# A change to a kernel

A Trainium2 kernel in Tile for eight cores. Each change is traced through the code before it is run; then its result is given, and at the end why.

## The inputs

From the reference program:

~~~python
D_MODEL = 1024
BATCH = 1
SEQ = 1024
DEPTH = 2
CHUNK = 64
Q_BLOCK = 128
NORM_EPS = 1e-6
SB_HEADS = 8
SB_HEAD_DIM = 64
SB_WIDTH = SB_HEADS * SB_HEAD_DIM
POOL_WINDOWS = (2, 4, 8, 16)
POOL_GROUPS = len(POOL_WINDOWS)
POOL_WIDTH = D_MODEL - SB_WIDTH
POOL_GROUP_DIM = POOL_WIDTH // POOL_GROUPS
EVEN_IN_WIDTH = 3 * SB_WIDTH + POOL_WIDTH
EVEN_MIX_WIDTH = SB_WIDTH + POOL_WIDTH
GLA_HEADS = 4
GLA_KEY_WIDTH = D_MODEL // 2
GLA_VALUE_WIDTH = D_MODEL
GLA_KEY_DIM = GLA_KEY_WIDTH // GLA_HEADS
GLA_VALUE_DIM = GLA_VALUE_WIDTH // GLA_HEADS
GLA_GATE_RANK = 16
GLA_TAU = 16.0
ODD_IN_WIDTH = 2 * GLA_KEY_WIDTH + 2 * GLA_VALUE_WIDTH + GLA_GATE_RANK
FFN_HIDDEN = 2816
CONV_WIDTH = 3
N_EVEN = (DEPTH + 1) // 2
N_ODD = DEPTH // 2
kernel_name = "hybrid_stickbreak_pool_gla_convffn"
_drawn_inputs = setup_float32
def setup_float32(seed: int = 0) -> dict:
    key = jax.random.key(0)
    ks = jax.random.split(key, 20)
    f32 = jnp.float32
    def nrm(k, shape, scale):
        return jax.random.normal(k, shape, f32) * scale
    return {
        "x": nrm(ks[0], (BATCH, SEQ, D_MODEL), 1.0),
        "mix_norm_even": 1.0 + nrm(ks[1], (N_EVEN, D_MODEL), 0.02),
        "w_in_even": nrm(ks[2], (N_EVEN, D_MODEL, EVEN_IN_WIDTH), D_MODEL ** -0.5),
        "sb_q_gain": 1.0 + nrm(ks[3], (N_EVEN, SB_HEAD_DIM), 0.02),
        "sb_k_gain": 1.0 + nrm(ks[4], (N_EVEN, SB_HEAD_DIM), 0.02),
        "pool_w": nrm(ks[5], (N_EVEN, POOL_GROUPS, POOL_GROUP_DIM, POOL_GROUP_DIM), POOL_GROUP_DIM ** -0.5),
        "pool_scale": 1.0 + nrm(ks[6], (N_EVEN, POOL_WIDTH), 0.1),
        "w_out_even": nrm(ks[7], (N_EVEN, EVEN_MIX_WIDTH, D_MODEL), EVEN_MIX_WIDTH ** -0.5),
        "mix_norm_odd": 1.0 + nrm(ks[8], (N_ODD, D_MODEL), 0.02),
        "w_in_odd": nrm(ks[9], (N_ODD, D_MODEL, ODD_IN_WIDTH), D_MODEL ** -0.5),
        "gla_w_a2": nrm(ks[10], (N_ODD, GLA_GATE_RANK, GLA_KEY_WIDTH), GLA_GATE_RANK ** -0.5),
        "gla_b_a": nrm(ks[11], (N_ODD, GLA_KEY_WIDTH), 0.01),
        "gla_o_gain": 1.0 + nrm(ks[12], (N_ODD, GLA_VALUE_DIM), 0.02),
        "w_out_odd": nrm(ks[13], (N_ODD, GLA_VALUE_WIDTH, D_MODEL), GLA_VALUE_WIDTH ** -0.5),
        "ffn_norm": 1.0 + nrm(ks[14], (DEPTH, D_MODEL), 0.02),
        "ffn_w_up": nrm(ks[15], (DEPTH, D_MODEL, 2 * FFN_HIDDEN), D_MODEL ** -0.5),
        "ffn_conv_w": nrm(ks[16], (DEPTH, CONV_WIDTH, 2 * FFN_HIDDEN), CONV_WIDTH ** -0.5),
        "ffn_conv_b": nrm(ks[17], (DEPTH, 2 * FFN_HIDDEN), 0.01),
        "ffn_w_down": nrm(ks[18], (DEPTH, FFN_HIDDEN, D_MODEL), FFN_HIDDEN ** -0.5),
    }
def setup_float32(seed=0):
    import zlib
    import numpy as np
    out = dict(_drawn_inputs(seed))
    spreads = {}
    factors = {'mix_norm_even': 2.816,
     'sb_q_gain': 8.0,
     'sb_k_gain': 8.0,
     'mix_norm_odd': 3.473,
     'gla_b_a': 22.145,
     'gla_o_gain': 21.871,
     'ffn_norm': 2.878,
     'ffn_conv_b': 6.012}
    for name, (base, spread) in spreads.items():
        noise = np.random.default_rng([zlib.crc32(name.encode()), seed]).standard_normal(out[name].shape)
        drawn = base * np.exp(spread * noise) if base else spread * noise
        out[name] = __import__('jax').numpy.asarray(drawn.astype(out[name].dtype))
    for name, factor in factors.items():
        out[name] = (out[name] * factor).astype(out[name].dtype)
    return out
def setup_inputs():
    return {k: jnp.asarray(v).astype(jnp.bfloat16) for k, v in setup_float32(0).items()}
~~~

## The kernel

This version passes the check below.

~~~python
import contextlib
import numpy as np
import ml_dtypes
import concourse.bass as bass
import concourse.tile as tile
from concourse import mybir
from concourse.replica_groups import get_hbm_peer
BF = mybir.dt.bfloat16
F32 = mybir.dt.float32
AF = mybir.ActivationFunctionType
OP = mybir.AluOpType
GROUPS = [list(range(8))]
D = 1024
HID = 2816
NT = HID // 128
NH = NT // 2
E = mybir.EngineType
ORDERED = {E.PE, E.Activation, E.DVE, E.Pool, E.SP}
def input_shard_spec():
    return {}
def _const_table():
    p = np.arange(128)
    eye = np.eye(128)
    mask = np.where(p[None, :] >= p[:, None], -1.0e30, 0.0)
    blk = np.where((p[:, None] // 64) == (p[None, :] // 64), 1.0 / 64, 0.0)
    one_d = np.full((128, 128), 1.0 / 1024)
    one_v = np.full((128, 128), 1.0 / 256)
    same = (p[:, None] // 64) == (p[None, :] // 64)
    suf = np.where(same & (p[:, None] > p[None, :]), 1.0 / 16, 0.0)
    suf2 = np.where(p[:, None] > p[None, :], 1.0 / 16, 0.0)
    chk = np.zeros((128, 8))
    chk[:64, 0] = 1.0 / 16
    chk[64:, 1] = 1.0 / 16
    return np.concatenate([eye, mask, blk, one_d, one_v, suf, chk, suf2], axis=1).astype(ml_dtypes.bfloat16)
def _core_table():
    out = np.zeros((8, 128, 400))
    wins = (2, 4, 8, 16)
    t = np.arange(128)
    for c in range(8):
        w = wins[c // 2]
        s = np.arange(128)
        band = (s[:, None] <= t[None, :]) & (s[:, None] > t[None, :] - w)
        cnt0 = np.minimum(t + 1, w)
        out[c, :, 0:128] = band / cnt0[None, :] - np.eye(128)
        out[c, :, 128:256] = band / float(w) - np.eye(128)
        prev = (s[:, None] - 128) > (t[None, :] - w)
        out[c, :, 256:384] = prev / float(w)
        out[c, :, 384:388] = 0.0 if c == 0 else 1.0
        out[c, :, 388:396] = (np.arange(8) < c)[None, :]
    return out.astype(ml_dtypes.bfloat16)
def kernel(tc, ins, outs):
    nc = tc.nc
    out = outs[0]
    pid_p = nc.gpsimd.partition_id()
    ctab = nc.inline_tensor(_const_table(), name="ctab")
    ktab = nc.inline_tensor(_core_table(), name="ktab")
    with (
        tc.sbuf_pool(name="cst", bufs=1) as cst,
        tc.sbuf_pool(name="ring", bufs=11) as ring,
        tc.psum_pool(name="ps", bufs=8) as ps,
        tc.manual_schedule(engines=ORDERED),
    ):
        def bank(dt=F32, shape=None, nm="A"):
            return ps.tile(shape or [128, 512], dt, tag="A", name=nm)
        def zbank(nm="Z"):
            return [bank(nm=f"{nm}{i}") for i in range(2)]
        def wtile(nm):
            return ring.tile([128, 4096], BF, tag="w", name=nm)
        ident_t = cst.tile([128, 128], BF, name="ident")
        nc.sync.dma_start(out=ident_t[:], in_=ctab[:, 0:128])
        ident = ident_t[:]
        rowa = cst.tile([16, 128], BF, name="rowa")
        nc.scalar.dma_start(out=rowa[0:8, :], in_=ins["mix_norm_even"][0, :].rearrange("(k p) -> k p", p=128))
        nc.scalar.dma_start(out=rowa[8:9, 0:64], in_=ins["sb_q_gain"][:, :])
        nc.scalar.dma_start(out=rowa[8:9, 64:128], in_=ins["sb_k_gain"][:, :])
        ctb = cst.tile([128, 776], BF, name="ctb")
        def warm(n, w=128):
            wb = bank(nm="warm")
            for _ in range(n):
                nc.tensor.matmul(wb[:, 0:w], lhsT=zt[:, 0:128], rhs=zt[:, 0:w], start=True, stop=True)
        mixT = cst.tile([128, 8, 132], BF, name="mixT")
        mixR = cst.tile([128, 8, 132], BF, name="mixR")
        Li = cst.tile([128, 8, 130], BF, name="Li")
        Si = cst.tile([128, 8, 128], BF, name="Si")
        outer = contextlib.ExitStack()
        cc = outer.enter_context(tc.collective(replica_groups=GROUPS, shared_outs=[mixR[:], Li[:], Si[:]], sems=3))
        def alltoall(i, dst, src):
            inc = cc.remote_dma_broadcast_einops(dst, src, remote_sem=cc.sems[i], rearrange="R p S f -> S p R f")
            cc.wait_inc(cc.sems[i], inc, acquire=[dst])
        wcomb = cst.tile([128, 8, D], BF, name="wcomb", tag="wcomb")
        kt = cst.tile([128, 400], BF, name="kt")
        xo = cst.tile([128, 8, 132], BF, name="xo")
        hm = cst.tile([128, 12], F32, name="hm")
        rows = cst.tile([32, 128], BF, name="rows")
        cmask = ctb[:, 0:128]
        blk64 = ctb[:, 128:256]
        ones_d = ctb[:, 256:384]
        ones_v = ctb[:, 384:512]
        sufm = ctb[:, 512:640]
        chk = ctb[:, 640:642]
        sufm2 = ctb[:, 648:776]
        cvec = [cst.tile([128, 176], F32, name=f"cv{l}") for l in range(2)]
        vec = cst.tile([128, 26], F32, name="vec")
        g_odd, g_ffn, o_gain = vec[:, 0:8], [vec[:, 8:16], vec[:, 16:24]], vec[:, 24:26]
        wo_in = ins["w_in_odd"][0]
        wa = cst.tile([128, 8, 16], BF, name="wa")
        wa2 = cst.tile([17, 512], BF, name="wa2")
        zt = cst.tile([128, 512], BF, name="zt")
        eps = cst.tile([128, 1], F32, name="eps")
        psc = cst.tile([128, 1], F32, name="psc")
        wus, wds0, wds1 = {}, {}, {}
        def gate(w, src):
            nc.gpsimd.tensor_copy(w[0:1, 0:1], src)
        def up_load(c, after=None):
            wu = wtile(f"wu0_{c}")
            v = wu[:].rearrange("p (k s c) -> p k s c", k=8, s=2)
            for s in range(2):
                if after is not None:
                    gate(v[:, 0, s, :], after)
                nc.sync.dma_start(out=v[:, :, s, :], in_=ins["ffn_w_up"][0, :, s * HID + c * 256:s * HID + (c + 1) * 256].rearrange("(k p) c -> p k c", p=128))
            wus[0, c] = v
        def up_load1(c, after=None):
            wu = wtile(f"wu1_{c}")
            n = min(256, NH * 128 - c * 256)
            v = wu[:].rearrange("p (k s c) -> p k s c", k=8, s=2)
            for s in range(2):
                if after is not None:
                    gate(v[:, 0, s, :], after)
                nc.sync.dma_start(out=v[:, :, s, 0:n], in_=ins["ffn_w_up"][1, :, bass.ds(par_s * (NH * 128) + (s * HID + c * 256), n)].rearrange("(k p) c -> p k c", p=128))
            wus[1, c] = v
        def wd_load0(c, after=None):
            wd = wtile(f"wd0_{c}")
            r = min(4, NT - 4 * c)
            wds0[c] = wd[:].rearrange("p (t d) -> p t d", t=4)
            if after is not None:
                gate(wds0[c][:, 0, :], after)
            nc.sync.dma_start(out=wds0[c][:, 0:r, :], in_=ins["ffn_w_down"][0, c * 512:c * 512 + r * 128, :].rearrange("(t p) d -> p t d", p=128))
        def wd_load1(c, after=None):
            wd = wtile(f"wd1_{c}")
            r = min(4, NH - 4 * c)
            wds1[c] = wd[:].rearrange("p (t d) -> p t d", t=4)
            if after is not None:
                gate(wds1[c][:, 0, :], after)
            nc.sync.dma_start(out=wds1[c][:, 0:r, :], in_=ins["ffn_w_down"][1, bass.ds(par_s * (NH * 128) + c * 512, r * 128), :].rearrange("(t p) d -> p t d", p=128))
        def in_load(c0, nm):
            wt = wtile(nm)
            v = wt[:].rearrange("p (k c) -> p k c", k=8)
            nc.sync.dma_start(out=v, in_=wo_in[:, c0:c0 + 512].rearrange("(k p) c -> p k c", p=128))
            return v
        def out_load(j):
            wt = wtile(f"wo{j}")
            v = wt[:].rearrange("p (t d) -> p t d", t=4)
            nc.sync.dma_start(out=v, in_=ins["w_out_odd"][0, j * 512:(j + 1) * 512, :].rearrange("(t p) d -> p t d", p=128))
            return v
        with (
            tc.sbuf_pool(name="early", bufs=1) as ep,
            tc.sbuf_pool(name="early2", bufs=2) as ep2,
        ):
            xTp = ep.tile([128, 8, 1028], BF, name="xTp")
            nc.vector.memset(xTp[:, :, 0:4], 0.0)
            xT = [xTp[:, :, 4 + h * 512:4 + (h + 1) * 512] for h in range(2)]
            ssq = ep.tile([128, 8], F32, name="ssq")
            wsl = ep.tile([128, 8, 320], BF, name="wsl")
            pw = ep.tile([128, 64], BF, name="pw")
            psb = ep.tile([128, 1], BF, name="psb")
            cr = [ep.tile([88, 2, 128], BF, name=f"cr{l}") for l in range(2)]
            xw = [wtile(f"xw{i}")[:].rearrange("p (b d) -> p b d", b=4) for i in range(2)]
            xt = [xw[i // 2][:, (i % 2) * 2:(i % 2) * 2 + 2, :] for i in range(4)]
            xts = [xt[i // 2][:, i % 2, :] for i in range(8)]
            def x_load(i):
                nc.sync.dma_start(out=xt[i], in_=ins["x"][0, i * 256:(i + 1) * 256, :].rearrange("(b p) d -> p b d", p=128))
            x_load(0)
            x_load(1)
            nc.vector.memset(zt[:], 0.0)
            nc.vector.memset(eps[:], 1e-6)
            nc.vector.memset(mixT[:, 0, 0:4], 0.0)
            win = ins["w_in_even"][0, :, :].rearrange("(k p) c -> p k c", p=128)
            for s in range(2):
                nc.gpsimd.dma_start(out=wsl[:, :, s * 64:s * 64 + 64], in_=win[:, :, bass.ds(pid_p * 64 + s * 512, 64)])
            for i in range(2, 4):
                nc.gpsimd.memset(xt[i][0:1, 0, 0:2], 0.0)
                x_load(i)
            nc.gpsimd.dma_start(out=wsl[:, :, 128:192], in_=win[:, :, bass.ds(pid_p * 64 + 1024, 64)])
            grp = pid_p // 2
            par_p = pid_p % 2
            nc.gpsimd.dma_start(out=wsl[:, :, 192:320], in_=win[:, :, bass.ds(grp * 128 + 1536, 128)])
            nc.gpsimd.dma_start(out=kt[:], in_=ktab[bass.ds(pid_p, 1), :, :].rearrange("o p f -> p (o f)"))
            nc.gpsimd.memset(wcomb[0:1, 0, 0:2], 0.0)
            nc.gpsimd.memset(wcomb[64:65, 0, 0:2], 0.0)
            nc.sync.dma_start(out=ctb[:], in_=ctab[:, 128:904])
            we = ins["w_out_even"]
            def wcomb_load(s):
                nc.sync.dma_start(out=wcomb[s * 64:(s + 1) * 64, :, :], in_=we[0, s * 512:(s + 1) * 512, :].rearrange("(r p) d -> p r d", p=64))
            def cr_load(l):
                nc.sync.dma_start(out=cr[l][:, 0, :], in_=ins["ffn_conv_w"][l, 0:2, :].rearrange("j (t p) -> (j t) p", p=128))
                nc.sync.dma_start(out=cr[l][0:44, 1, :], in_=ins["ffn_conv_w"][l, 2, :].rearrange("(t p) -> t p", p=128))
                nc.sync.dma_start(out=cr[l][44:88, 1, :], in_=ins["ffn_conv_b"][l, :].rearrange("(t p) -> t p", p=128))
            wcomb_load(0)
            par_s = nc.sync.partition_id() % 2
            nc.sync.dma_start(out=rows[0:8, :], in_=ins["mix_norm_odd"][0, :].rearrange("(k p) -> k p", p=128))
            nc.sync.dma_start(out=rows[8:24, :], in_=ins["ffn_norm"][:, :].rearrange("l (k p) -> (l k) p", p=128))
            nc.sync.dma_start(out=rows[24:26, :], in_=ins["gla_o_gain"][0, :].rearrange("(k p) -> k p", p=128))
            wcomb_load(1)
            cr_load(0)
            up_load(0)
            cr_load(1)
            wd_load0(0)
            nc.sync.dma_start(out=wa[:], in_=wo_in[:, 3072:3088].rearrange("(k p) c -> p k c", p=128))
            nc.sync.dma_start(out=wa2[0:16, :], in_=ins["gla_w_a2"][0])
            nc.sync.dma_start(out=wa2[16:17, :], in_=ins["gla_b_a"][:, :])
            up_load(1)
            up_load(2)
            wd_load0(1)
            up_load(3)
            up_load(4)
            nc.gpsimd.dma_start(out=pw[:], in_=ins["pool_w"][0, bass.ds(grp, 1), :, bass.ds(pid_p % 2 * 64, 64)].rearrange("g c e -> c (g e)"))
            nc.gpsimd.dma_start(out=psb[64:128, :], in_=ins["pool_scale"][0:1, bass.ds(pid_p * 64, 64)].rearrange("o c -> c o"))
            warm(7, 512)
            nc.scalar.preload_act_table_set("natural_log_exp_and_others")
            def square(i):
                junk = ep2.tile([128, D], BF, name="junk", tag="w", bufs=3)
                nc.scalar.activation(junk[:], xts[i], AF.Square, accum_out=ssq[:, i:i + 1])
            def trans(i, on_act=False):
                tp = bank(BF, [128, 8, 128], "tp")
                for k in range(8):
                    nc.tensor.transpose(tp[:, k, :], xts[i][:, k * 128:(k + 1) * 128], ident)
                dst = xT[i // 4][:, :, (i % 4) * 128:(i % 4) * 128 + 128]
                if on_act:
                    nc.scalar.copy(dst, tp[:])
                else:
                    nc.vector.tensor_copy(dst, tp[:])
            vea = ep.tile([128, 9], F32, name="vea")
            g_even, qk_gain = vea[:, 0:8], vea[:, 8:9]
            prod = ep.tile([128, 8, 128], F32, name="prod")
            whi = ep.tile([128, 8, 128], BF, name="whi")
            wlo = ep.tile([128, 8, 128], BF, name="wlo")
            wvx = ep.tile([128, 8, 128], BF, name="wvx")
            trans(0)
            square(0)
            trans(1, True)
            vps = bank(BF, [128, 1024], "vps")
            nc.tensor.transpose(vps[:, 0:9], rowa[0:9, :], ident[0:9, 0:9])
            nc.vector.tensor_copy(vea[:], vps[:, 0:9])
            trans(2)
            square(1)
            trans(3, True)
            warm(6, 512)
            g_b = g_even.unsqueeze(2)
            for k in (0, 4):
                nc.vector.tensor_tensor(whi[:, k:k + 4, :], wsl[:, k:k + 4, 0:128], g_b[:, k:k + 4].to_broadcast([128, 4, 128]), OP.mult)
            nc.vector.tensor_tensor(prod[:], wsl[:, :, 0:128], g_b.to_broadcast([128, 8, 128]), OP.mult)
            nc.vector.tensor_tensor(wlo[:], prod[:], whi[:], OP.subtract)
            square(2)
            square(3)
            fs, ws, wTs = {}, {}, {}
            Qs = [ep.tile([128, 512], BF, name=f"Qs{h}") for h in range(2)]
            KK = [ep.tile([128, 512], BF, name=f"KK{h}") for h in range(2)]
            Kl = [ep.tile([64, 512], BF, name=f"Kl{h}") for h in range(2)]
            vx = [ep.tile([128, 128], BF, name=f"vx{i}") for i in range(8)]
            mx = ep.tile([128, 8], F32, name="mx")
            mxe = ep.tile([128, 8], BF, name="mxe")
            rx = ep.tile([128, 8], F32, name="rx")
            def stats(h):
                cs = slice(h * 4, h * 4 + 4)
                nc.vector.tensor_scalar(mx[:, cs], ssq[:, cs], 1.0 / 1024, 1e-6, OP.mult, OP.add)
                nc.vector.tensor_scalar(mxe[:, cs], mx[:, cs], 1e-6, None, OP.mult)
                nc.scalar.activation(rx[:, cs], mx[:, cs], AF.Ln)
                nc.scalar.activation(rx[:, cs], rx[:, cs], AF.Exp, scale=-0.5)
            qks = {}
            def qk_mm(h, half):
                if half == 0:
                    qks[h] = bank(nm="qk")
                qk = qks[h]
                for k in range(8):
                    nc.tensor.matmul(qk[:], lhsT=(whi, wlo)[half][:, k, :], rhs=xT[h][:, k, :], start=(half == 0 and k == 0), stop=(half == 1 and k == 7))
                if half == 1:
                    sq = ep2.tile([128, 512], BF, name="sq")
                    nc.scalar.activation(sq[:], qk[:], AF.Square)
                    return qk, sq
            def qk_ms(h, sq):
                ms = bank(nm="ms")
                nc.tensor.matmul(ms[:], lhsT=blk64, rhs=sq[:], start=True, stop=False)
                for j in range(4):
                    i = h * 4 + j
                    nc.tensor.matmul(ms[:, j * 128:(j + 1) * 128], lhsT=mxe[:, i:i + 1].to_broadcast([128, 128]),
                                     rhs=ident, start=False, stop=(j == 3))
                return ms
            def qk_norm(h, qk, ms):
                rs = ep2.tile([128, 512], F32, name="rs")
                nc.scalar.activation(rs[:], ms[:], AF.Ln)
                nc.scalar.activation(rs[:], rs[:], AF.Exp, scale=-0.5)
                n = ep2.tile([128, 512], F32, name="n")
                nc.vector.scalar_tensor_tensor(n[:], qk[:], qk_gain, rs[:], OP.mult, OP.mult)
                nc.vector.tensor_copy(Qs[h][0:64, :], n[0:64, :])
                nc.scalar.activation(KK[h][0:64, :], n[64:128, :], AF.Copy)
                nc.vector.tensor_copy(KK[h][64:128, :], n[64:128, :])
                nc.vector.tensor_tensor(Qs[h][64:128, :], n[0:64, :], Qs[h][0:64, :], OP.subtract)
                nc.vector.tensor_tensor(Kl[h][:], n[64:128, :], KK[h][64:128, :], OP.subtract)
            def vx_mm(i):
                vp = bank(nm="vp")
                for k in range(8):
                    nc.tensor.matmul(vp[:, 0:128], lhsT=xT[i // 4][:, k, (i % 4) * 128:(i % 4) * 128 + 128], rhs=wvx[:, k, :],
                                     start=(k == 0), stop=(k == 7))
                if i < 2:
                    nc.vector.tensor_scalar(vx[i][:], vp[:, 0:128], rx[:, i:i + 1], None, OP.mult)
                else:
                    nc.scalar.activation(vx[i][:], vp[:, 0:128], AF.Copy, scale=rx[:, i:i + 1])
            def att_z(i):
                n = (i + 1) * 128
                q = Qs[i // 4]
                qs = slice((i % 4) * 128, (i % 4) * 128 + 128)
                f = ep2.tile([128, 1024], F32, name="f")
                fs[i] = f
                for b0 in range(0, n, 512):
                    b1 = min(b0 + 512, n)
                    last = b1 == n
                    kb = b0 // 512
                    z = bank(nm="z")
                    m = b1 - b0
                    nc.tensor.matmul(z[:, 0:m], lhsT=q[:, qs], rhs=KK[kb][:, 0:m], start=True, stop=False)
                    nc.tensor.matmul(z[:, 0:m], lhsT=q[0:64, qs], rhs=Kl[kb][:, 0:m], start=False, stop=not last)
                    if last:
                        nc.tensor.matmul(z[:, m - 128:m], lhsT=ident, rhs=cmask, start=False, stop=True)
                    nc.scalar.activation(f[:, b0:b1], z[:, 0:m], AF.Sigmoid, scale=-0.125)
            def att_s(i):
                n = (i + 1) * 128
                f = fs[i]
                P = ep2.tile([128, 1025], F32, name="P")
                nc.vector.memset(P[:, n:n + 1], 1.0)
                nc.vector.tensor_tensor_scan(P[:, 0:n][:, ::-1], f[:, 0:n][:, ::-1], f[:, 0:n][:, ::-1], 1.0, OP.mult, OP.bypass)
                w = ep2.tile([128, 1024], BF, name="w", tag="w", bufs=3)
                (nc.vector if i in (0, 1, 4) else nc.gpsimd).tensor_tensor(w[:, 0:n], P[:, 1:n + 1], P[:, 0:n], OP.subtract)
                ws[i] = w
            def att_t(i):
                w = ws[i]
                wp = bank(BF, [128, 8, 128], "wp")
                for j in range(i + 1):
                    nc.tensor.transpose(wp[:, j, :], w[:, j * 128:(j + 1) * 128], ident)
                wT = ep2.tile([128, 8, 128], BF, name="wT")
                nc.scalar.activation(wT[:, 0:i + 1, :], wp[:, 0:i + 1, :], AF.Copy)
                wTs[i] = wT
            def att_v(i):
                wT = wTs[i]
                op = bank(nm="op")
                for j in range(i + 1):
                    nc.tensor.matmul(op[0:64, 0:128], lhsT=vx[j][:, 0:64], rhs=wT[:, j, :], start=(j == 0), stop=(j == i))
                cp = nc.vector.tensor_copy if i < 4 else nc.scalar.copy
                cp(mixT[0:64, i, 4:132], op[0:64, 0:128])
                if i < 7:
                    cp(mixT[0:64, i + 1, 0:4], op[0:64, 124:128])
            def pool(h):
                pl = bank(nm="pl")
                for j in range(4):
                    i = h * 4 + j
                    bsel = kt[:, 0:128] if i == 0 else kt[:, 128:256]
                    reg = pl[64:128, j * 128:(j + 1) * 128]
                    nc.tensor.matmul(reg, lhsT=vx[i][:, 64:128], rhs=bsel, start=True, stop=(i == 0))
                    if i > 0:
                        nc.tensor.matmul(reg, lhsT=vx[i - 1][:, 64:128], rhs=kt[:, 256:384], start=False, stop=True)
                plv = pl[64:128, :].rearrange("p (j t) -> p j t", j=4)
                nc.scalar.activation(mixT[64:128, h * 4:h * 4 + 4, 4:132], plv, AF.Copy, scale=psc[64:128, :])
                m = 4 - h
                nc.scalar.activation(mixT[64:128, h * 4 + 1:h * 4 + 1 + m, 0:4], plv[:, 0:m, 124:128], AF.Copy, scale=psc[64:128, :])
            def aux_vecs():
                vps = bank(BF, [128, 1024], "vps")
                nc.tensor.transpose(vps[:, 0:26], rows[0:26, :], ident[0:26, 0:26])
                nc.vector.tensor_copy(vec[:], vps[:, 0:26])
                for l in range(2):
                    cp = bank(BF, [128, 1024], "cp")
                    nc.tensor.transpose(cp[:, 0:88], cr[l][:, 0, :], ident[0:88, 0:88])
                    nc.tensor.transpose(cp[:, 88:176], cr[l][:, 1, :], ident[0:88, 0:88])
                    nc.vector.tensor_copy(cvec[l][:], cp[:, 0:176])
            stats(0)
            qk_mm(0, 0)
            trans(4)
            trans(5)
            square(4)
            square(5)
            qk0, sq0 = qk_mm(0, 1)
            trans(6)
            trans(7)
            square(6)
            square(7)
            nc.vector.tensor_tensor(wvx[:, :, 0:64], wsl[:, :, 128:192], g_b.to_broadcast([128, 8, 64]), OP.mult)
            wxp = bank(BF, [128, 8, 128], "wxp")
            for k in range(8):
                nc.tensor.transpose(wxp[:, k, :], wsl[:, k, 192:320], ident)
            wxT = ep2.tile([128, 8, 128], BF, name="wxT", tag="w", bufs=3)
            nc.vector.tensor_copy(wxT[:], wxp[:])
            stats(1)
            nc.vector.tensor_copy(psc[64:128, :], psb[64:128, :])
            nc.vector.tensor_copy(hm[:], kt[:, 384:396])
            nc.gpsimd.tensor_copy(xo[:], xTp[:, :, bass.ds(pid_p * 128, 132)])
            ms0 = qk_ms(0, sq0)
            qk_mm(1, 0)
            wpp = bank(nm="wpp")
            for k in range(8):
                nc.tensor.matmul(wpp[:, k * 64:(k + 1) * 64], lhsT=wxT[:, k, :], rhs=pw[:], start=True, stop=True)
            nc.vector.tensor_tensor(wvx[:, :, 64:128], wpp[:].rearrange("p (k c) -> p k c", k=8), g_b.to_broadcast([128, 8, 64]), OP.mult)
            qk_norm(0, qk0, ms0)
            qk1, sq1 = qk_mm(1, 1)
            vx_mm(0)
            ms1 = qk_ms(1, sq1)
            vx_mm(1)
            qk_norm(1, qk1, ms1)
            nc.scalar.preload_act_table_set("sigmoid_and_others")
            att_z(3)
            vx_mm(2)
            att_s(3)
            att_z(2)
            vx_mm(3)
            att_s(2)
            vx_mm(4)
            vx_mm(5)
            att_z(7)
            att_s(7)
            vx_mm(6)
            vx_mm(7)
            att_z(6)
            att_t(3)
            pool(0)
            att_s(6)
            att_v(3)
            att_t(2)
            att_z(5)
            pool(1)
            att_v(2)
            att_s(5)
            order = [7, 6, 5, 4, 1, 0]
            for n in range(3, 9):
                if n < 6:
                    att_z(order[n])
                att_t(order[n - 3])
                if n < 6:
                    att_s(order[n])
                if n >= 4:
                    att_v(order[n - 4])
                if n == 5:
                    aux_vecs()
            nc.scalar.preload_act_table_set("natural_log_exp_and_others")
            att_v(0)
        alltoall(0, mixR[:], mixT[:])
        wd_load0(2, mixR[0:1, 0, 0:1])
        for c in range(5, 11):
            up_load(c)
            if c % 2 == 0:
                wd_load0(c // 2)
        with tc.sbuf_pool(name="late", bufs=1) as lp, tc.sbuf_pool(name="late2", bufs=3) as lp2:
            LNEXP, SILU = "natural_log_exp_and_others", "silu_and_others"
            def norm_h(xg, n, sqs, nm, pad0=0, pad=0, h=None):
                ms = bank(nm="msn")
                for m in range(8):
                    if m == 6:
                        warm(pad0)
                    nc.tensor.matmul(ms[:, 0:n], lhsT=ones_d, rhs=sqs[:, m, :], start=(m == 0), stop=(m == 7))
                warm(pad)
                rs = lp.tile([128, n], F32, name=f"rs_{nm}", tag="rsn")
                nc.scalar.activation(rs[:], ms[:, 0:n], AF.Ln, bias=eps[:, 0:1])
                nc.scalar.activation(rs[:], rs[:], AF.Exp, scale=-0.5)
                if h is None:
                    h = lp.tile([128, 8, n], BF, name=f"h_{nm}", tag="hn")
                for m in (0, 2, 4):
                    nc.vector.tensor_tensor(h[:, m:m + 2, :], xg[:, m:m + 2, :], rs[:].unsqueeze(1).to_broadcast([128, 2, n]), OP.mult)
                for m in (6, 7):
                    nc.gpsimd.tensor_tensor(h[:, m, :], xg[:, m, :], rs[:], OP.mult)
                return h
            def gain_mult(xg, x, gain):
                for m in range(8):
                    (nc.gpsimd if m >= 6 else nc.vector).tensor_scalar(xg[:, m, :], x[:, m, :], gain[:, m:m + 1], None, OP.mult)
            def ffn(h, n, act_of, down):
                m = n - 2
                cv = cvec[0]
                ys = {}
                def tap(t, s, j):
                    ch = s * NT + t
                    u, y = ys[t, s]
                    nc.vector.scalar_tensor_tensor(y[:], u[:, j:j + m], cv[:, j * 44 + ch:j * 44 + ch + 1], y[:], OP.mult, OP.add)
                def up(t, s):
                    u = bank(nm="u")
                    for k in range(8):
                        nc.tensor.matmul(u[:, 0:n], lhsT=wus[0, t // 2][:, k, s, (t % 2) * 128:(t % 2) * 128 + 128], rhs=h[:, k, :], start=(k == 0), stop=(k == 7))
                    ch = s * NT + t
                    y = lp2.tile([128, m], F32, name=f"y{s}")
                    nc.scalar.activation(y[:], u[:, 2:n], AF.Identity, scale=cv[:, 88 + ch:89 + ch], bias=cv[:, 132 + ch:133 + ch])
                    ys[t, s] = (u, y)
                    tap(t, s, 1)
                def finish(t):
                    sa = lp2.tile([128, m], F32, name="sa")
                    nc.scalar.activation(sa[:], ys[t, 0][1][:], AF.Silu)
                    nc.gpsimd.tensor_tensor(act_of(t), sa[:], ys[t, 1][1][:], OP.mult)
                for t in range(NT):
                    up(t, 0)
                    if t >= 1:
                        tap(t - 1, 1, 0)
                        finish(t - 1)
                    up(t, 1)
                    tap(t, 0, 0)
                    down(t)
                tap(NT - 1, 1, 0)
                finish(NT - 1)
            x1 = lp.tile([128, 8, 132], F32, name="x1", tag="x1")
            sq1 = lp.tile([128, 8, 132], BF, name="sq1", tag="sq")
            xg = lp.tile([128, 8, 132], F32, name="xg0", tag="xg")
            xz = [zbank("xA"), zbank("xB")]
            def xreg(m, n):
                return xz[m // 4][(m // 2) % 2][:, (m % 2) * n:(m % 2) * n + n]
            def xpair(q, n):
                return xz[q // 2][q % 2][:, 0:2 * n].rearrange("p (a b) -> p a b", a=2)
            warm(20)
            for m in range(8):
                ms = slice(m * 128, (m + 1) * 128)
                for r in range(8):
                    nc.tensor.matmul(xreg(m, 132), lhsT=wcomb[:, r, ms], rhs=mixR[:, r, :], start=(r == 0 and m % 2 == 0), stop=(r == 7 and m % 2 == 1))
            for q in range(4):
                qs = slice(2 * q, 2 * q + 2)
                nc.vector.tensor_tensor(x1[:, qs, :], xpair(q, 132), xo[:, qs, :], OP.add)
                nc.scalar.activation(sq1[:, qs, :], x1[:, qs, :], AF.Square)
            gain_mult(xg, x1, g_ffn[0])
            h0 = norm_h(xg, 132, sq1, "f0", 8, 12)
            nc.scalar.preload_act_table_set(SILU)
            ya = [zbank("ya"), zbank("yb")]
            for q in range(4):
                nc.tensor.matmul(ya[q // 2][q % 2][:, 0:260], lhsT=zt[:, 0:128], rhs=zt[:, 0:260], start=True, stop=False)
            def yslice(m):
                return ya[m // 4][(m // 2) % 2][:, (m % 2) * 130:(m % 2) * 130 + 130]
            acts0 = {}
            def act0(t):
                acts0[t] = lp2.tile([128, 130], BF, name="act", tag="act", bufs=6)
                return acts0[t][:]
            def down0(t, ms=range(8)):
                for m in ms:
                    nc.tensor.matmul(yslice(m), lhsT=wds0[t // 4][:, t % 4, m * 128:(m + 1) * 128], rhs=acts0[t][:], start=False, stop=(t == NT - 1 and m % 2 == 1))
            wk = in_load(512, "wk")
            wv0 = in_load(1024, "wv0")
            wv1 = in_load(1536, "wv1")
            wq = in_load(0, "wq")
            wr = [in_load(2048 + j * 512, f"wr{j}") for j in range(2)]
            wos = [out_load(j) for j in range(2)]
            ffn(h0, 132, act0, lambda t: down0(t - 3) if t >= 3 else None)
            down0(NT - 3)
            for m in range(0, 8, 2):
                for t in (NT - 2, NT - 1):
                    down0(t, (m, m + 1))
            nc.scalar.preload_act_table_set(LNEXP)
            x2 = lp.tile([128, 8, 130], F32, name="x2")
            sq2 = lp.tile([128, 8, 130], BF, name="sq2", tag="sq")
            xg = lp.tile([128, 8, 130], F32, name="xg1", tag="xg")
            for q in range(4):
                qs = slice(2 * q, 2 * q + 2)
                nc.vector.tensor_tensor(x2[:, qs, :], ya[q // 2][q % 2][:, 0:260].rearrange("p (a b) -> p a b", a=2), x1[:, qs, 2:132], OP.add)
                nc.scalar.activation(sq2[:, qs, :], x2[:, qs, :], AF.Square)
            gain_mult(xg, x2, g_odd)
            h1 = norm_h(xg, 130, sq2, "m1", 8, 24)
            def proj_tok(w, p, ks):
                for k in ks:
                    nc.tensor.matmul(p[:], lhsT=h1[:, k, 2:130], rhs=w[:, k, :], start=(k == 0), stop=(k == 7))
            def proj_ch(w, t, nm):
                p = bank(nm=nm)
                for k in range(8):
                    nc.tensor.matmul(p[:, 0:130], lhsT=w[:, k, t * 128:(t + 1) * 128], rhs=h1[:, k, :], start=(k == 0), stop=(k == 7))
                return p
            aT = lp.tile([17, 128], BF, name="aT")
            nc.gpsimd.memset(aT[:], 1.0)
            ap_ = bank(nm="ap")
            for k in range(8):
                nc.tensor.matmul(ap_[0:16, 0:128], lhsT=wa[:, k, :], rhs=h1[:, k, 2:130], start=(k == 0), stop=(k == 7))
            nc.vector.tensor_copy(aT[0:16, :], ap_[0:16, 0:128])
            kp = bank(nm="kp")
            proj_tok(wk, kp, range(2))
            gp = bank(nm="gp")
            nc.tensor.matmul(gp[:], lhsT=aT[:], rhs=wa2[:], start=True, stop=True)
            proj_tok(wk, kp, range(2, 8))
            ga = lp.tile([128, 512], F32, name="ga")
            nc.scalar.activation(ga[:], gp[:], AF.Abs)
            nc.scalar.activation(ga[:], ga[:], AF.Exp, scale=-1.0)
            nc.scalar.activation(ga[:], ga[:], AF.Ln, bias=1.0)
            la = lp.tile([128, 512], BF, name="la")
            nc.vector.scalar_tensor_tensor(la[:], gp[:], 0.0, ga[:], OP.min, OP.subtract)
            vv = lp.tile([128, 1024], BF, name="vv")
            vp0 = bank(nm="vp")
            proj_tok(wv0, vp0, range(5))
            tp2 = bank(nm="tp2")
            for hd in range(4):
                nc.tensor.matmul(tp2[:, hd * 2:hd * 2 + 2], lhsT=la[:, hd * 128:(hd + 1) * 128], rhs=chk, start=True, stop=True)
            ed = lp.tile([128, 512], F32, name="ed")
            kd2 = lp.tile([128, 512], BF, name="kd2")
            dp2 = bank(nm="dp2")
            nc.tensor.matmul(dp2[:], lhsT=sufm2, rhs=la[:], start=True, stop=True)
            nc.scalar.activation(ed[:], dp2[:], AF.Exp)
            nc.vector.tensor_tensor(kd2[:], kp[:], ed[:], OP.mult)
            proj_tok(wv0, vp0, range(5, 8))
            nc.scalar.activation(vv[:, 0:512], vp0[:], AF.Copy)
            dec = lp.tile([128, 4, 2], F32, name="dec")
            nc.scalar.activation(dec[:], tp2[:, 0:8].rearrange("p (h c) -> p h c", c=2), AF.Exp)
            Lo = lp.tile([128, 8, 130], BF, name="Lo")
            Lp = zbank("Lp")
            def state(p):
                for hd in (2 * p, 2 * p + 1):
                    nc.tensor.matmul(Lp[p][:, (hd % 2) * 256:(hd % 2) * 256 + 256], lhsT=kd2[:, hd * 128:(hd + 1) * 128],
                                     rhs=vv[:, hd * 256:(hd + 1) * 256], start=True, stop=True)
                nc.vector.tensor_copy(Lo[:, 4 * p:4 * p + 4, 0:128], Lp[p][:].rearrange("p (s c) -> p s c", s=4))
            vp1 = bank(nm="vp")
            proj_tok(wv1, vp1, range(4))
            state(0)
            proj_tok(wv1, vp1, range(4, 8))
            Pl = lp.tile([128, 4], F32, name="Pl")
            nc.vector.tensor_tensor(Pl[:], dec[:, :, 0], dec[:, :, 1], OP.mult)
            Pb = Pl[:].unsqueeze(2).to_broadcast([128, 4, 2])
            Phi = Lo[:, :, 128].rearrange("p (h s) -> p h s", s=2)
            nc.vector.tensor_copy(Phi, Pb)
            nc.vector.tensor_tensor(Lo[:, :, 129].rearrange("p (h s) -> p h s", s=2), Pb, Phi, OP.subtract)
            nc.scalar.activation(vv[:, 512:1024], vp1[:], AF.Copy)
            state(1)
            alltoall(1, Li[:], Lo[:])
            kd = lp.tile([64, 512], BF, name="kd")
            dp = bank(nm="dp")
            nc.tensor.matmul(dp[0:64, :], lhsT=sufm[:, 0:64], rhs=la[:], start=True, stop=True)
            nc.scalar.activation(ed[0:64, :], dp[0:64, :], AF.Exp)
            nc.vector.tensor_tensor(kd[:], kp[0:64, :], ed[0:64, :], OP.mult)
            qT = lp.tile([128, 4, 130], BF, name="qT")
            qd = lp.tile([128, 4, 130], BF, name="qd")
            for hd in range(4):
                qp = proj_ch(wq, hd, "qp")
                nc.scalar.activation(qT[:, hd, :], qp[:, 0:130], AF.Copy, scale=128.0 ** -0.5)
            nc.gpsimd.tensor_copy(qd[:, :, 0:2], qT[:, :, 0:2])
            nc.vector.tensor_tensor(qd[:, :, 2:66], qT[:, :, 2:66], dec[:, :, 0:1].to_broadcast([128, 4, 64]), OP.mult)
            nc.vector.tensor_tensor(qd[:, :, 66:130], qT[:, :, 66:130], Pl[:].unsqueeze(2).to_broadcast([128, 4, 64]), OP.mult)
            kv = zbank("kv")
            for hd in range(4):
                nc.tensor.matmul(kv[hd // 2][:, (hd % 2) * 256:(hd % 2) * 256 + 256], lhsT=kd[:, hd * 128:(hd + 1) * 128],
                                 rhs=vv[0:64, hd * 256:(hd + 1) * 256], start=True, stop=True)
            Sx = lp.tile([128, 8, 128], F32, name="Sx")
            So = lp.tile([128, 8, 128], BF, name="So")
            kv0 = lp.tile([128, 4, 256], BF, name="kv0s")
            nc.vector.memset(So[:, 0, :], 0.0)
            Pr = lp.tile([128, 8], F32, name="Pr")
            nc.vector.tensor_tensor(Pr[:], Li[:, :, 128], Li[:, :, 129], OP.add)
            nc.gpsimd.tensor_copy(So[:, 1, :], Li[:, 0, 0:128])
            for r in range(1, 7):
                prev = Li[:, 0, 0:128] if r == 1 else Sx[:, r, :]
                nc.vector.scalar_tensor_tensor(Sx[:, r + 1, :], prev, Pr[:, r:r + 1], Li[:, r, 0:128], OP.mult, OP.add)
            nc.gpsimd.tensor_copy(So[:, 2:6, :], Sx[:, 2:6, :])
            nc.vector.tensor_copy(So[:, 6:8, :], Sx[:, 6:8, :])
            for p in range(2):
                nc.scalar.copy(kv0[:, 2 * p:2 * p + 2, :], kv[p][:].rearrange("p (b c) -> p b c", c=256))
            nc.scalar.preload_act_table_set(SILU)
            alltoall(2, Si[:], So[:])
            up_load1(0, Si[0:1, 0, 0:1])
            up_load1(1)
            outer.close()
            H2 = lp.tile([128, 2, 8, 130], BF, name="H2")
            yrecv = lp.tile([128, 1024], BF, name="yrecv")
            alls = cst.tile([128, 4, 8, 256], BF, name="alls", tag="wcomb")
            allt = [alls[:, q] for q in range(4)]
            c2 = outer.enter_context(tc.collective(replica_groups=GROUPS, shared_outs=[alls[:], H2[:], yrecv[:]], sems=6))
            cv1 = lp.tile([128, 8, 1, NH], F32, name="cv1")
            nc.gpsimd.tensor_copy(cv1[:], cvec[1][:].rearrange("p (a h t) -> p a h t", a=8, h=2)[:, :, bass.ds(par_p, 1), :])
            def to_partner(dst, src, sem):
                for arm in tc.SwitchCoreId([E.Pool], n=128):
                    peer = get_hbm_peer(arm.pa)
                    inc = peer.peer_dma_mask.bit_count()
                    c2.remote_dma(dst, src, remote_sem=sem, pid=peer.peer_pid, routing_id=peer.peer_routing_id, dma_engine_mask=peer.peer_dma_mask)
                c2.wait_inc(sem, inc, acquire=[dst])
            def oslice(c):
                return oz[c // 2][:, (c % 2) * 130:(c % 2) * 130 + 130]
            sr = lp.tile([128, 8, 130], F32, name="sr")
            for c in range(8):
                rp_ = proj_ch(wr[c // 4], c % 4, "rp")
                nc.scalar.activation(sr[:, c, :], rp_[:, 0:130], AF.Silu)
            oz = [bank(nm=f"o{b}") for b in range(4)]
            for c in range(8):
                hd, vs = c // 2, slice((c % 2) * 128, (c % 2) * 128 + 128)
                nc.tensor.matmul(oslice(c)[:, 2:66], lhsT=kv0[:, hd, vs], rhs=qT[:, hd, 2:66], start=(c % 2 == 0), stop=False)
                nc.tensor.matmul(oslice(c)[:, 66:130], lhsT=Lo[:, c, 0:128], rhs=qT[:, hd, 66:130], start=False, stop=False)
            for c in range(8):
                nc.vector.tensor_scalar(sr[:, c, :], sr[:, c, :], o_gain[:, c % 2:c % 2 + 1], None, OP.mult)
            nc.scalar.preload_act_table_set(LNEXP)
            mvs = []
            sqo = lp.tile([128, 8, 130], BF, name="sqo")
            ro = lp.tile([128, 4, 130], F32, name="ro")
            mg = lp.tile([128, 8, 130], BF, name="mg")
            tg = lp.tile([128, 8, 130], F32, name="tg", tag="xg")
            def opair(b):
                return oz[b][:, 0:260].rearrange("p (a c) -> p a c", a=2)
            for c in range(8):
                nc.tensor.matmul(oslice(c)[:, 0:2], lhsT=Si[:, c, :], rhs=qd[:, c // 2, 0:2], start=False, stop=False)
                nc.tensor.matmul(oslice(c)[:, 2:130], lhsT=Si[:, c, :], rhs=qd[:, c // 2, 2:130], start=False, stop=(c % 2 == 1))
            warm(6)
            for p in range(2):
                mv = bank(nm="mo")
                mvs.append(mv)
                for b in (2 * p, 2 * p + 1):
                    nc.scalar.activation(sqo[:, 2 * b:2 * b + 2, :], opair(b), AF.Square)
                    nc.vector.tensor_tensor(tg[:, 2 * b:2 * b + 2, :], opair(b), sr[:, 2 * b:2 * b + 2, :], OP.mult)
                for b in range(2):
                    for vh in range(2):
                        nc.tensor.matmul(mv[:, b * 130:b * 130 + 130], lhsT=ones_v, rhs=sqo[:, p * 4 + b * 2 + vh, :], start=(b == 0 and vh == 0), stop=(b == 1 and vh == 1))
                warm(4 if p == 0 else 10)
            for p in range(2):
                rv = ro[:, 2 * p:2 * p + 2, :]
                nc.scalar.activation(rv, mvs[p][:, 0:260].rearrange("p (a c) -> p a c", a=2), AF.Ln, bias=eps[:, 0:1])
                nc.scalar.activation(rv, rv, AF.Exp, scale=-0.5)
            for b in range(4):
                nc.vector.tensor_tensor(mg[:, 2 * b:2 * b + 2, :], tg[:, 2 * b:2 * b + 2, :], ro[:, b:b + 1, :].to_broadcast([128, 2, 130]), OP.mult)
            x3 = lp.tile([128, 8, 130], F32, name="x3", tag="x1")
            sq3 = lp.tile([128, 8, 130], BF, name="sq3", tag="sq")
            xg = lp.tile([128, 8, 130], F32, name="xg2", tag="xg")
            xz[:] = [zbank("xA"), zbank("xB")]
            for p in range(2):
                for m in range(8):
                    for c in range(4 * p, 4 * p + 4):
                        nc.tensor.matmul(xreg(m, 130), lhsT=wos[c // 4][:, c % 4, m * 128:(m + 1) * 128], rhs=mg[:, c, :], start=(c == 0 and m % 2 == 0), stop=(c == 7 and m % 2 == 1))
            for q in range(4):
                qs = slice(2 * q, 2 * q + 2)
                nc.vector.tensor_tensor(x3[:, qs, :], xpair(q, 130), x2[:, qs, :], OP.add)
                nc.scalar.activation(sq3[:, qs, :], x3[:, qs, :], AF.Square)
            gain_mult(xg, x3, g_ffn[1])
            nc.vector.tensor_scalar(xg[:, :, 0:2], xg[:, :, 0:2], hm[:, 0:1], None, OP.mult)
            norm_h(xg, 130, sq3, "f1", 8, 20, H2[:, 0])
            nc.scalar.preload_act_table_set(SILU)
            x3h = lp.tile([128, 8, 130], BF, name="x3h")
            x3l = lp.tile([128, 8, 130], BF, name="x3l")
            to_partner(H2[:, 1], H2[:, 0], c2.sems[4])
            wd_load1(0, H2[0:1, 1, 0, 0:1])
            for c in range(2, 6):
                up_load1(c)
                if c in (3, 5):
                    wd_load1({3: 1, 5: 2}[c])
            fin = [lp.tile([128, 256], BF, name=f"fin{i}") for i in range(4)]
            acts1 = lp.tile([128, 2, NH, 128], BF, name="acts1")
            ysend = lp.tile([128, 1024], BF, name="ysend")
            ys = {}
            def tap1(un, s, j):
                t, b0, nb = un
                u, y = ys[un, s]
                nc.vector.scalar_tensor_tensor(y, u[:, :, j:j + 128], cv1[:, 2 * j + s, :, t:t + 1].squeeze(1), y, OP.mult, OP.add)
            def up1(un, s):
                t, b0, nb = un
                u = bank(nm="u")[:, 0:nb * 130].rearrange("p (b n) -> p b n", b=nb)
                for k in range(8):
                    nc.tensor.matmul(u, lhsT=wus[1, t // 2][:, k, s, (t % 2) * 128:(t % 2) * 128 + 128], rhs=H2[:, b0:b0 + nb, k, :], start=(k == 0), stop=(k == 7))
                y = lp2.tile([128, 2, 128], F32, name=f"z{s}")[:, 0:nb, :]
                nc.scalar.activation(y, u[:, :, 2:130], AF.Identity, scale=cv1[:, 4 + s, :, t:t + 1].squeeze(1), bias=cv1[:, 6 + s, :, t:t + 1].squeeze(1))
                ys[un, s] = (u, y)
                tap1(un, s, 1)
            def finish1(un, eng):
                t, b0, nb = un
                sa = lp2.tile([128, 2, 128], F32, name="sa1")[:, 0:nb, :]
                nc.scalar.activation(sa, ys[un, 0][1], AF.Silu)
                eng.tensor_tensor(acts1[:, b0:b0 + nb, t, :], sa, ys[un, 1][1], OP.mult)
            yp = []
            def down_p(t):
                if t == 0:
                    yp[:] = [bank(nm=f"yp{b}") for b in range(2)]
                for b in range(2):
                    nc.tensor.matmul(yp[b][:], lhsT=acts1[:, 1, t, :], rhs=wds1[t // 4][:, t % 4, b * 512:(b + 1) * 512], start=(t == 0), stop=(t == NH - 1))
            yo = {}
            def down_o(q, ts):
                if q not in yo:
                    yo[q] = bank(nm=f"yo{q}")
                    for m in range(2):
                        reg = yo[q][:, m * 128:(m + 1) * 128]
                        nc.tensor.matmul(reg, lhsT=x3h[:, q * 2 + m, 2:130], rhs=ident, start=(m == 0), stop=False)
                        nc.tensor.matmul(reg, lhsT=x3l[:, q * 2 + m, 2:130], rhs=ident, start=False, stop=False)
                for t in ts:
                    nc.tensor.matmul(yo[q][:, 0:256], lhsT=acts1[:, 0, t, :], rhs=wds1[t // 4][:, t % 4, q * 256:(q + 1) * 256], start=False, stop=(t == NH - 1))
            units = [(t, b, 1) for b in range(2) for t in range(3)] + [(t, 0, 2) for t in range(3, NH)]
            for i, un in enumerate(units):
                up1(un, 0)
                if i >= 1:
                    tap1(units[i - 1], 1, 0)
                    finish1(units[i - 1], nc.gpsimd)
                up1(un, 1)
                tap1(un, 0, 0)
                if 5 <= i < 9:
                    ms = slice(2 * i - 10, 2 * i - 8)
                    nc.gpsimd.tensor_copy(x3h[:, ms, :], x3[:, ms, :])
                    nc.gpsimd.tensor_tensor(x3l[:, ms, :], x3[:, ms, :], x3h[:, ms, :], OP.subtract)
                if i >= 5:
                    down_p(i - 5)
            tap1(units[-1], 1, 0)
            finish1(units[-1], nc.vector)
            down_o(0, range(NH - 2))
            down_p(NH - 2)
            down_o(1, range(2))
            down_p(NH - 1)
            nc.scalar.copy(ysend[:, 0:512], yp[0][:])
            nc.vector.tensor_copy(ysend[:, 512:1024], yp[1][:])
            to_partner(yrecv[:], ysend[:], c2.sems[5])
            down_o(0, range(NH - 2, NH))
            down_o(1, range(2, NH))
            down_o(2, range(NH))
            down_o(3, range(NH))
            for q in range(4):
                nc.vector.tensor_tensor(fin[q][:], yo[q][:, 0:256], yrecv[:, q * 256:(q + 1) * 256], OP.add)
                inc = c2.remote_dma_broadcast_einops(allt[q], fin[q][:], remote_sem=c2.sems[q], repeat="R p f -> S p R f")
                c2.wait_inc(c2.sems[q], inc, acquire=[allt[q]])
                nc.sync.dma_start(out=out[0, :, q * 256:(q + 1) * 256].rearrange("(r p) d -> p r d", p=128), in_=allt[q])
            outer.close()
~~~

## The check

Each version is built for the chip and then run in the instruction-level simulator with its race detector on. The run must end, and the outputs must be finite and agree with the reference within bounds. A version can fail by a data race, a semaphore race, a deadlock, NaN or inf, wrong values, a read of memory that it has not written, or a refusal by the build. The simulator fills memory that was never written with NaN and refuses most reads of bytes that still belong to an earlier tile. Tile gives a tile its slot at its first write; tiles of one tag take their slots in the order in which the code first writes them, while other ready work may be reordered; a deadlock over slots is found when the kernel is built. The race detector takes semaphore waits and drains, with what follows from them, as order. Queue order serves between TensorE's matmuls and transposes, except in the row-tile case below; on another engine it does not order a compute instruction's write after an earlier compute instruction's read, whatever the distance. It also counts as data races, when nothing orders them, two engines on one PSUM bank and 32-partition quadrant, reads included; two matmuls from different row tiles of one tiling mode into one bank and quadrant; and two Pool instructions in which different Q7 cores both read or both write the same 16 partitions, the cores being counted from each operand's start partition. A wait on an engine's compute instruction covers its earlier compute instructions. Most reads of SBUF or PSUM bytes last written under another tensor's name are refused, padding included.

## Change 1, to the kernel above

~~~diff
--- before.py
+++ after.py
@@ -4,6 +4,7 @@
 import concourse.bass as bass
 import concourse.tile as tile
 from concourse import mybir
+from concourse.libnrt import PhysicalAddress, get_dma_mask_from_physical, logical_to_physical_core_id
 from concourse.replica_groups import get_hbm_peer
 BF = mybir.dt.bfloat16
 F32 = mybir.dt.float32
@@ -655,6 +656,16 @@
             c2 = outer.enter_context(tc.collective(replica_groups=GROUPS, shared_outs=[alls[:], H2[:], yrecv[:]], sems=6))
             cv1 = lp.tile([128, 8, 1, NH], F32, name="cv1")
             nc.gpsimd.tensor_copy(cv1[:], cvec[1][:].rearrange("p (a h t) -> p a h t", a=8, h=2)[:, :, bass.ds(par_p, 1), :])
+            def to_first(q):
+                for arm in tc.SwitchCoreId([E.Pool], n=128):
+                    r = arm.logical % 8
+                    phys = [logical_to_physical_core_id(arm.logical - r + i, node_id_4=arm.node_id_4, trn_type="TRN2") for i in range(8)]
+                    masks = [get_dma_mask_from_physical(p, phys[0]) for p in phys]
+                    if r == 0:
+                        c2.wait_inc(c2.sems[q], sum(m.bit_count() for m in masks[1:]), acquire=[allt[q]])
+                    else:
+                        pa = PhysicalAddress.from_phys(phys[0], node_id=arm.node_id_4)
+                        c2.remote_dma(allt[q][:, r, :], allt[q][:, 0, :], remote_sem=c2.sems[q], pid=pa.pnc, routing_id=pa.rid, dma_engine_mask=masks[r])
             def to_partner(dst, src, sem):
                 for arm in tc.SwitchCoreId([E.Pool], n=128):
                     peer = get_hbm_peer(arm.pa)
@@ -726,7 +737,6 @@
                 up_load1(c)
                 if c in (3, 5):
                     wd_load1({3: 1, 5: 2}[c])
-            fin = [lp.tile([128, 256], BF, name=f"fin{i}") for i in range(4)]
             acts1 = lp.tile([128, 2, NH, 128], BF, name="acts1")
             ysend = lp.tile([128, 1024], BF, name="ysend")
             ys = {}
@@ -792,8 +802,7 @@
             down_o(2, range(NH))
             down_o(3, range(NH))
             for q in range(4):
-                nc.vector.tensor_tensor(fin[q][:], yo[q][:, 0:256], yrecv[:, q * 256:(q + 1) * 256], OP.add)
-                inc = c2.remote_dma_broadcast_einops(allt[q], fin[q][:], remote_sem=c2.sems[q], repeat="R p f -> S p R f")
-                c2.wait_inc(c2.sems[q], inc, acquire=[allt[q]])
+                nc.vector.tensor_tensor(allt[q][:, 0, :], yo[q][:, 0:256], yrecv[:, q * 256:(q + 1) * 256], OP.add)
+                to_first(q)
                 nc.sync.dma_start(out=out[0, :, q * 256:(q + 1) * 256].rearrange("(r p) d -> p r d", p=128), in_=allt[q])
             outer.close()
~~~

### Trace

1. The diff by hunks.
 - Imports: three names from `concourse.libnrt` are added. No buffer is touched.
 - `to_first(q)` is added: a switch over cores on Pool, with a wait on `c2.sems[q]` in one kind of arm and a `remote_dma` from `allt[q][:, 0, :]` to `allt[q][:, r, :]` in the other.
 - `fin`, four [128, 256] BF tiles of 512 bytes per partition, is removed.
 - In the last loop, the vector add now writes `allt[q][:, 0, :]`. The eight-core broadcast and its wait go, and `to_first(q)` comes in. The store `out=out[0, :, q * 256:(q + 1) * 256]` from `allt[q]` stays as it was.

2. Imports and space. `get_hbm_peer` from `concourse.replica_groups` was already used; the new helpers' bodies are not printed. Their results are used as core ids, bit masks (`m.bit_count()`) and an address with `pnc` and `rid`, which matches the form of `peer.peer_dma_mask`, `peer.peer_pid` and `peer.peer_routing_id`. Nothing printed contradicts it. Space shrinks by 4 × 512 = 2048 bytes per partition, so no space question arises.

3. The semaphore arithmetic. On core 0, `r = 0`, and the wait is `sum(m.bit_count() for m in masks[1:])`, over seven masks. On core 1 the arm sends with `dma_engine_mask=masks[1]`, on core 4 with `masks[4]`, on core 7 with `masks[7]`. Could the count and the senders disagree? The passing code waits for `peer.peer_dma_mask.bit_count()` for one send with that mask, so a send adds one per mask bit. Seven senders add exactly the seven summands. Each q has its own semaphore, `c2.sems[0]` to `c2.sems[3]`; `c2.sems[4]` and `c2.sems[5]` belong to `to_partner`. The wait needs the full total, so no part of the senders can meet it early.

4. Could the chain deadlock? Core 0 waits on Pool for seven sends. Cores 1 to 7 send and do not wait in the arm. Each sender's data depends on its own add, which depends on `yrecv`, filled by `to_partner(yrecv[:], ysend[:], c2.sems[5])`, which every core runs before this loop. Core 0 runs its own half of that exchange before reaching `to_first(0)`. No core needs something core 0 sends after its wait, so printed lines form no cycle.

5. The add's new destination. It reads `yo[q][:, 0:256]` from PSUM and `yrecv` from SBUF, and writes BF to SBUF. One PSUM input is legal for the Vector engine, and the output shape is [128, 256], equal to `fin[q]`. On core 0 the row 0 write and the incoming rows 1 to 7 are disjoint: for q = 0, row r covers elements 256·r to 256·r + 255 of the 2048. No overlap, hence no race between them. The send on core 3 reads its row 0 after the add, a dependency on one tile that Tile tracks. Readiness of core 0's `alls` for remote writes is the business of `tc.collective(... shared_outs=[alls[:], ...])`, which still names the tile; its handshake is not printed.

6. Now the store. It is outside the switch: `nc.sync.dma_start(out=..., in_=allt[q])`. Every core runs it, with all eight rows of `allt[q]` as source. Who writes those rows on each core?
 - Core 0: row 0 by its add, rows 1 to 7 by the seven senders, each into `allt[q][:, r, :]` of core 0. The wait covers them, with `acquire=[allt[q]]`. Complete.
 - Core 1: row 0 by its add. Its `remote_dma` names `allt[q][:, 1, :]`, but the destination is `pid=pa.pnc` of `phys[0]`, so the bytes land on core 0. No other core names core 1 as destination, since each arm addresses `phys[0]`. Rows 1 to 7 on core 1 receive nothing.
 - Core 4 and core 7: the same, with only row 0 written.
 In the version before, `repeat="R p f -> S p R f"` delivered all eight rows to all cores and every core waited. The removed `c2.wait_inc(c2.sems[q], inc, acquire=[allt[q]])` went with that delivery on seven of the eight cores.

7. What do rows 1 to 7 hold on core 1? `alls = cst.tile([128, 4, 8, 256], BF, name="alls", tag="wcomb")` lies in pool `cst` with `bufs=1`, in the slot of `wcomb`, [128, 8, 1024] BF. Both are 8192 elements, 16384 bytes per partition. `wcomb_load(0)` fills partitions 0 to 63 and `wcomb_load(1)` fills 64 to 127, all eight rows of 1024. For q = 0, rows 1 to 7 of `alls` are elements 256 to 2047, which are the rest of `wcomb[:, 0, :]` and all of `wcomb[:, 1, :]`. For q = 3 they are elements 6400 to 8191, again inside `wcomb`. So the bytes were last written under the name `wcomb`.

8. Is there some other write to `alls` that would take these bytes over? Going through the printed lines after its allocation: `allt` is used only in `to_first` and in the final loop. There is no memset, and no earlier collective writes it. `H2` and `yrecv`, the other shared tiles of `c2`, are separate tiles of pool `lp`. Listing a tile in `shared_outs` moves no data. On core 1 the arm holding `acquire=[allt[q]]` is not the arm taken. Nothing closes the suspicion.

9. Consequence. On cores 1 to 7 the first store, q = 0, reads seven rows of `w_out_even` weights left in the slot. The check refuses most reads of bytes last written under another tensor's name. It does not matter whether those cores' outputs are compared, since the read itself is refused. Were it let through, cores 1 to 7 would store weights in 896 of 1024 tokens, finite and wrong. The store on core 1 also carries no guard that would skip it.

10. Remaining places. The semaphore on cores 1 to 7 is neither raised nor waited on, so it stays consistent. `outer.close()` runs on all cores as before; what it waits for is not printed. The Pool arms contain only DMA issue and a wait, with no PSUM operand.

11. Weighing. The semaphore counts, the disjoint rows and the operand rules hold. The fault is certain on every schedule: on seven cores the store of q = 0 reads rows that no one writes under `alls`, in a slot still filled by `wcomb`. Wrong values would only follow if the refusal did not come first. The forecast is a refused read of another tile's bytes; the residual chance of a pass rests on how an unseen part treats a tile listed in `shared_outs`.

Verdict before the run: it reads memory that it has not written, or goes out of bounds (chance of passing: 13 in 100).

### Result

The version read memory that it had not written, or went out of bounds.

~~~text
concourse.bass_interp.WorkerFailure: Worker process crashed during simulation: 2 (exit code 1), 6 (exit code 1)
Worker 2 raised RuntimeError: Attempt to read data for sbuf tensor alls_2067 (id: 247) accessed memory that's potentially conflicting with
- wcomb_121 (line 91, id: 13)
(The other workers' errors are in this exception's `raised`, and on stderr.)
~~~

## Trying a fix

Steps 6, 7 and 9 found it: worker 2's store reads `alls_2067` (id 247) where bytes still belong to `wcomb_121` (line 91, id 13). A repair can confine the store to core 0, whose rows alone are complete; the `r == 0` arm already holds the matching `wait_inc`.

~~~diff
--- before.py
+++ after.py
@@ -664,4 +664,5 @@
                     if r == 0:
                         c2.wait_inc(c2.sems[q], sum(m.bit_count() for m in masks[1:]), acquire=[allt[q]])
+                        nc.gpsimd.dma_start(out=out[0, :, q * 256:(q + 1) * 256].rearrange("(r p) d -> p r d", p=128), in_=allt[q])
                     else:
                         pa = PhysicalAddress.from_phys(phys[0], node_id=arm.node_id_4)
@@ -805,4 +806,3 @@
                 nc.vector.tensor_tensor(allt[q][:, 0, :], yo[q][:, 0:256], yrecv[:, q * 256:(q + 1) * 256], OP.add)
                 to_first(q)
-                nc.sync.dma_start(out=out[0, :, q * 256:(q + 1) * 256].rearrange("(r p) d -> p r d", p=128), in_=allt[q])
             outer.close()
~~~

Cores 1 to 7 then read only row 0 of `allt[q]`, which their own add wrote. On core 0 the store waits in its arm for the seven senders' count and the local add. It is issued from Pool, the engine the switch covers. The main risk is a check that compares or requires finite outputs on all eight cores; the smaller ones are an ordinary DMA inside an arm and the unprinted mask helpers. A pass is more likely than not. Chance of passing: 66 in 100.

The patched version passed the check.

The pass bears out that the common store was the fault. It is a cure: only core 0 stores, after its arm's count, and no core reads a row that nobody filled. It gives up the copies of `out` on cores 1 to 7, and moves the store from the sync queue to Pool's. The pass shows that this check does not need those copies. The patched version was not run on a chip.

## Why change 1 failed

The rule comes from the check's text: most reads of bytes last written under another tensor's name are refused. Before the change, `repeat="R p f -> S p R f"` delivered every row of `allt[q]` to every core, and the store waited for that count on each. No wait alone could replace it, since the padding at the join supplies a count, not data. A chip would store old `w_out_even` weights in 896 of 1024 rows on seven cores (not run).

The trace in hindsight. Steps 6 to 8 decided it: the store on every core, the single destination, the slot of `wcomb`.

Step 4, "Core 0 waits on Pool for seven sends", is false: `wait_inc` executes nothing there, and later accesses of `allt[q]` wait. Its finding of no cycle stands.

Step 10, "is neither raised nor waited on", is false: the join pads cores 1 to 7 to the largest count over the arms, and the store after it waits for that. The same step's "only DMA issue and a wait" has the fault of step 4.

Step 2 on the helpers and step 5 on the handshake rest on left-out code; the patched version passed with both as they were. The failing run settles the doubt in step 11: `shared_outs` did not count as a write.

To carry over. When a broadcast to all cores becomes a gather to one, check every later reader of the gathered buffer: on the other cores the rows that the gather no longer delivers are unfilled unless something else writes them, so the reader must run on the receiving core alone or read only rows that its own core has filled.
